# A change to a kernel

A Trainium2 kernel in Tile. Each change is traced through the code before it is run; then its result is given, and at the end why.

## The inputs

From the reference program:

~~~python
D_MODEL = 1024
BATCH = 1
SEQ = 512
DEPTH = 1
HEAD_DIM = 128
HEADS_PER_GROUP = 4
DILATION_GROUPS = ((128, 1), (512, 4), (2048, 16))
N_GROUPS = 3
ATT_WIDTH = HEADS_PER_GROUP * HEAD_DIM
QKV_WIDTH = N_GROUPS * ATT_WIDTH
BAND_BLOCK = 128
LRU_WIDTH = D_MODEL
LRU_BLOCKS = 16
LRU_BLOCK_DIM = LRU_WIDTH // LRU_BLOCKS
CONV_WIDTH = 4
LRU_C = 8.0
N_BRANCHES = 2
NORM_EPS = 1e-6
NEG_INF = -1e30
SPLIT_SIZES = (QKV_WIDTH, QKV_WIDTH, QKV_WIDTH, ATT_WIDTH, LRU_WIDTH, LRU_WIDTH, N_BRANCHES * D_MODEL)
IN_WIDTH = 3 * QKV_WIDTH + ATT_WIDTH + 2 * LRU_WIDTH + N_BRANCHES * D_MODEL
DEPTH_2 = 2
HEAD_DIM_2 = 64
GM_GROUPS = 4
GM_CHUNK = 128
GM_WIDTH = GM_GROUPS * HEAD_DIM_2
DA_HEADS = 4
DA_QK_DIM = HEAD_DIM_2 // 2
DA_V_DIM = HEAD_DIM_2
DA_QK_WIDTH = DA_HEADS * 2 * DA_QK_DIM
DA_WIDTH = DA_HEADS * DA_V_DIM
NSA_HEADS = 8
NSA_KV_GROUPS = 2
NSA_WIDTH = NSA_HEADS * HEAD_DIM_2
NSA_KV_WIDTH = NSA_KV_GROUPS * HEAD_DIM_2
CMP_LEN = 32
CMP_STRIDE = 16
SLC_LEN = 64
def setup_inputs(seed=0):
    out = dict(first_inputs(seed))
    for name, value in second_inputs(seed + 1).items():
        if name != "x":
            out[name + "_2"] = value
    return out
def setup_inputs(seed=0):
    import zlib
    import numpy as np
    out = dict(_drawn_inputs(seed))
    spreads = {}
    factors = {'b_mod': 4.075,
     'g_pre': 3.17,
     'conv_b': 6.705,
     'b_rg': 64.0,
     'b_ig': 52.069,
     'g_post': 3.913,
     'gm_ln_g_2': 8.0,
     'gm_b_s_2': 2.962,
     'da_lambda_2': 8.0,
     'da_sub_g_2': 6.299,
     'nsa_cmp_pe_2': 48.731}
    for name, (base, spread) in spreads.items():
        noise = np.random.default_rng([zlib.crc32(name.encode()), seed]).standard_normal(out[name].shape)
        drawn = base * np.exp(spread * noise) if base else spread * noise
        out[name] = __import__('jax').numpy.asarray(drawn.astype(out[name].dtype))
    for name, factor in factors.items():
        out[name] = (out[name] * factor).astype(out[name].dtype)
    return out
~~~

## The kernel

This version passes the check below. Parts that the changes do not touch are left out, as marked.

~~~python
import math
import numpy as np
import concourse.bass as bass
import concourse.tile as tile
from concourse import mybir
F32 = mybir.dt.float32
F32R = mybir.dt.float32r
AF = mybir.ActivationFunctionType
ALU = mybir.AluOpType
AX = mybir.AxisListType.X
S = 512
D = 1024
NT = 4
KD = 8
# ... lines 15 to 24 left out
NPC = _o
# ... lines 26 to 34 left out
def make_consts():
# ... lines 36 to 65 left out
    rot = np.zeros((4, 128, S), f)
    for t, half in ((0, 32), (2, 16)):
        inv = f(10000.0) ** (-np.arange(half, dtype=f) / f(half))
        ang = (np.arange(S, dtype=f)[:, None] * inv[None, :]).astype(f)
# ... lines 70 to 76 left out
class Steps(list):
    pass
class TagPool:
    def __init__(self, pool, bufs):
        self.pool, self.bufs = pool, bufs
    def tile(self, shape, dt, name, tag):
        return self.pool.tile(shape, dt, name=name, tag=tag, bufs=self.bufs[tag])
class Norm:
    def __init__(self, P, xs):
        self.P, self.xs = P, xs
        self.parts, self.bc, self.count = {}, {}, [0, 0]
    def begin(self, hf):
        self.sums(hf)
        self.root(hf)
    def finish(self, hf):
        self.begin(hf)
        for c in range(KD):
            self.step(c, hf)
    def chunk(self, c, hf):
        P, nc = self.P, self.P.nc
        sq = P.q()
# ... lines 98 to 101 left out
        if 0 < n < KD - 1:
            nc.gpsimd.tensor_tensor(parts[-1], parts[-1], sq, op=ALU.add)
        else:
            parts.append(sq)
    def sums(self, hf):
        P, nc = self.P, self.P.nc
        ps = self.bc[hf] = P.att()
        parts = self.parts[hf]
        for i, p in enumerate(parts):
            for b in range(2):
                nc.tensor.matmul(ps[:, b:b + 1], p[:, b * 128:(b + 1) * 128], P.ones[:, 0:1], start=(i == 0 and b == 0),
                                 stop=(i == len(parts) - 1 and b == 1))
    def root(self, hf, dst=None):
        P, nc = self.P, self.P.nc
        st, r = P.t(2), P.t(2)
        nc.vector.tensor_scalar(st, self.bc[hf][:, 0:2], 1.0 / D, EPS, op0=ALU.mult, op1=ALU.add)
        nc.gpsimd.tensor_tensor(r, st, P.mhalf.to_broadcast([128, 2]), op=ALU.pow)
        dg = P.q()
        nc.vector.tensor_tensor(dg.rearrange("p (a b) -> p a b", a=2),
                                P.ident[:, None, :].to_broadcast([128, 2, 128]),
                                r[:, :, None].to_broadcast([128, 2, 128]), op=ALU.mult)
        self.bc[hf] = P.att()[:, 0:256] if dst is None else dst
        nc.tensor.matmul(self.bc[hf], P.ones, dg, start=True, stop=True)
class NormMod(Norm):
    def __init__(self, P, xs, a, b):
# ... lines 127 to 151 stand in the diff
        self.gp, self.nxt = gp, nxt
    def step(self, c, hf):
        P, nc = self.P, self.P.nc
        hs = slice(hf * 256, (hf + 1) * 256)
        t = self.xs[c][:, hs]
        nc.vector.scalar_tensor_tensor(t, t, self.gp[:, c:c + 1], self.bc[hf], op0=ALU.mult, op1=ALU.mult)
        nc.vector.tensor_add(P.x[c][:, hs], P.x[c][:, hs], t)
        self.nxt.chunk(c, hf)
class NormFinal(Norm):
    def __init__(self, P):
        super().__init__(P, P.x)
        self.scaled = []
    def chunk(self, c, hf):
        super().chunk(c, hf)
        if hf:
            if c % 2 == 0:
                self.scaled.append(self.P.s(shape=(128, 2, 256)))
            self.P.nc.scalar.activation(self.scaled[-1][:, c % 2], self.xs[c][:, 256:512], AF.Copy,
                                        scale=self.P.col("final_g", c))
    def step(self, c, hf):
        P, nc = self.P, self.P.nc
        hs = slice(hf * 256, (hf + 1) * 256)
        if hf == 0:
            t = P.q()
            nc.vector.scalar_tensor_tensor(t, self.xs[c][:, hs], P.col("final_g", c), self.bc[hf], op0=ALU.mult,
                                           op1=ALU.mult)
            nc.sync.dma_start(P.out[c * 128:(c + 1) * 128, hs], t)
            return
        t = self.scaled[c // 2]
        if c > 5:
            nc.vector.tensor_mul(t[:, c % 2], t[:, c % 2], self.bc[hf])
            nc.sync.dma_start(P.out[c * 128:(c + 1) * 128, hs], t[:, c % 2])
        elif c % 2:
            nc.vector.tensor_tensor(t, t, self.bc[hf][:, None, :].to_broadcast([128, 2, 256]), op=ALU.mult)
            nc.sync.dma_start(P.out[(c - 1) * 128:(c + 1) * 128, hs].rearrange("(a p) n -> p a n", a=2), t)
class Prog:
    def __init__(self, tc, A, out):
        self.tc, self.nc, self.A, self.out = tc, tc.nc, A, out
        self.uid = 0
        self.bg, self.fg = [], []
        self.flip = 0
        self.hold = (0, None)
        self.later = []
    def nm(self, p):
        self.uid += 1
        return f"{p}{self.uid}"
    def s(self, dt=F32, shape=(128, 512)):
        return self.sp.tile(list(shape), dt, name=self.nm("s"), tag="s")
    def sm(self, shape=(128, 1280), dt=F32):
        return self.sp.tile(list(shape), dt, name=self.nm("sm"), tag="sm")
    def pT(self, shape=(128, 1280), dt=F32):
        return self.sp.tile(list(shape), dt, name=self.nm("pT"), tag="pT")
    def q(self, dt=F32, shape=(128, 256)):
        return self.sp.tile(list(shape), dt, name=self.nm("q"), tag="q")
    def t(self, n=8):
        return self.tp.tile([128, n], F32, name=self.nm("t"), tag="t")
    def acc(self):
        return self.pa.tile([128, 512], F32, name=self.nm("acc"), tag="acc")
    def att(self):
        return self.pt.tile([128, 512], F32, name=self.nm("att"), tag="att")
    def col(self, name, i=0, n=1):
        o = PC[name] + i
        return self.pc[:, o:o + n]
    def k(self, name, n, o=0):
        return self.cc[:, CC[name] + o:CC[name] + o + n]
    def evac(self, out, ps):
        self.flip ^= 1
        if self.flip:
            self.nc.scalar.activation(out, ps, AF.Copy)
        else:
            self.nc.vector.tensor_copy(out, ps)
    def tick(self, n=1):
        for _ in range(2):
            if self.fg:
                self.fg.pop(0)()
        for _ in range(n):
# ... lines 228 to 232 left out
    def catch_up(self):
        for _ in range(3):
            if self.later:
                self.later.pop(0)()
    def pipeline(self, units, offs, dense=(), every=1, start=0, pin=()):
        dense = list(dense)
        for step in range(len(units) + max(offs)):
# ... lines 240 to 243 left out
            for st, off in enumerate(offs):
# ... lines 245 to 254 left out
    def wload(self, pieces, kc, w):
        raw = self.wp.tile([128, kc, w], F32, name=self.nm("raw"), tag="raw")
        for c, ap in pieces:
            wd = ap.shape[1]
            self.nc.sync.dma_start(raw[:, :, c:c + wd], ap.rearrange("(k p) n -> p k n", p=128))
        return raw
    def split(self, src, hi, lo):
        n, ins = self.hold
        if n:
            self.hold = (n - 1, ins)
            with self.tc.issue_after(ins[0]), self.tc.issue_after(ins[1]):
                self.nc.scalar.activation(hi, src, AF.Copy)
                self.nc.vector.tensor_sub(lo, src, hi.bitcast(F32))
            return
        self.nc.scalar.activation(hi, src, AF.Copy)
        self.nc.vector.tensor_sub(lo, src, hi.bitcast(F32))
    def wsplit(self, src, shape):
        hi = self.wp.tile(shape, F32R, name=self.nm("hi"), tag="hi")
        lo = self.wp.tile(shape, F32R, name=self.nm("lo"), tag="lo")
        h, l = hi, lo
        if len(src.shape) == 4:
            h = hi.rearrange("p k (a b) -> p k a b", a=src.shape[2])
            l = lo.rearrange("p k (a b) -> p k a b", a=src.shape[2])
        self.split(src, h, l)
        return hi, lo
    def mm3(self, ps, hi, lo, xh, xl, kc):
        mm = self.nc.tensor.matmul
        for k in range(kc):
            mm(ps, hi[:, k, :], xh[k], start=(k == 0), stop=False)
        for k in range(kc):
            mm(ps, lo[:, k, :], xh[k], start=False, stop=False)
        for k in range(kc):
            self.last_mm = mm(ps, hi[:, k, :], xl[k], start=False, stop=(k == kc - 1)).ins
    def stepsF(self, pieces, w, kc, xh, xl, cb, view=None, att=()):
        st = {}
        def load():
            st["raw"] = self.wload(pieces, kc, w)
        def step(m):
            if not st:
                load()
            raw = st["raw"]
            src = raw[:, :, m * 128:(m + 1) * 128] if view is None else view(raw, m)
            hi, lo = self.wsplit(src, [128, kc, 128])
            ps = self.att() if m in att else self.acc()
            self.mm3(ps, hi, lo, xh, xl, kc)
# ... lines 300 to 303 left out
        out.load = load
# ... lines 305 to 308 left out
    def stepsT(self, pieces, w, xh, xl, cb, att=()):
        mm = self.nc.tensor.matmul
        st = {}
        def load():
            st["raw"] = self.wload(pieces, KD, w)
        def step(tb):
            if not st:
                load()
            if tb == 0:
                raw = st["raw"]
                st["ws"] = [self.wsplit(raw[:, 4 * a:4 * a + 4, :], [128, 4, w]) for a in range(2)]
            ws = st["ws"]
            ps = (self.att() if tb in [0] else self.acc())[:, 0:w]
            ts = slice(tb * 128, (tb + 1) * 128)
            for i, (x, part) in enumerate(((xh, 0), (xh, 1), (xl, 0))):
# ... lines 324 to 330 left out
        out.load = load
# ... lines 332 to 335 left out
    def head_loads(self, i):
        l, s = divmod(i, 3)
        if s == 1:
            w = self.A["w_in_2"][l]
            aps = w[:, 512:768], w[:, 768:1024]
        else:
            aps = self.A["ffn_w_gate_2"][l, s // 2][:, 0:256], self.A["ffn_w_up_2"][l, s // 2][:, 0:256]
        return [lambda ap=ap: self.wload([(0, ap)], KD, 256) for ap in aps]
    def head_prep(self, loads, alloc=None):
        self.pre = {}
        raws = {}
        def one(n):
            if n < 2:
                raws[n] = loads[n]()
            src = raws[n % 2][:, :, (n // 2) * 128:(n // 2 + 1) * 128]
            if alloc is None:
                hi, lo = self.wsplit(src, [128, KD, 128])
                parts = [lambda k: hi[:, k, :], lambda k: lo[:, k, :]]
            else:
                parts = []
                for get in alloc[2 * n:2 * n + 2]:
                    w = 4 if get == self.s else KD
                    parts.append([get(shape=(128, w, 128), dt=F32R) for _ in range(KD // w)])
                hi, lo = ([t[k // (KD // len(t))][:, k % (KD // len(t)), :] for k in range(KD)] for t in parts)
                if len(parts[0]) == len(parts[1]) == 1:
                    self.split(src, parts[0][0], parts[1][0])
                else:
                    for a in range(2):
                        h, l = (t[a] if len(t) == 2 else t[0][:, a * 4:a * 4 + 4, :] for t in parts)
                        self.split(src[:, a * 4:a * 4 + 4, :], h, l)
                parts = [hi.__getitem__, lo.__getitem__]
            self.pre[n] = parts
        return [lambda n=n: one(n) for n in (0, 2, 1, 3)]
    def head_half(self, hf, xh, xl, hooks={}):
        mm = self.nc.tensor.matmul
        if hf == 0:
            self.done = [(*parts, self.acc() if n % 2 == 0 else self.att()) for n, parts in sorted(self.pre.items())]
        hs = slice(hf * 256, (hf + 1) * 256)
# ... lines 374 to 384 left out
    def head(self, cbs, xh, xl):
        self.head_half(1, xh, xl)
        for cb, (_, _, ps) in zip(cbs, self.done):
            cb(ps)
# ... lines 389 to 391 left out
    def tail(self, loads, xh, xl, upd, norm, steps=False, prep=None, wide={}, fill={}):
        mm = self.nc.tensor.matmul
        ws = []
        def product(c, hf):
            hs = slice(hf * 256, (hf + 1) * 256)
            if c in wide:
                hi, lo, ah, al = wide[c]
                ah, al = ([t[:, hs] for t in a] for a in (ah, al))
            else:
# ... lines 401 to 403 left out
                cs = slice((c % 2) * 128, (c % 2 + 1) * 128)
                hi, lo = ([t[:, k, cs] for k in range(4)] for t in ws[c // 2])
                ah, al = xh[hf], xl[hf]
# ... lines 407 to 419 left out
        nxt = getattr(norm, "nxt", None)
# ... lines 421 to 471 left out
    def mod_tasks(self, w_ap, cs, bias, dst):
        nc = self.nc
        st = {}
        def piece(k):
            def f():
                if k == 0:
                    st["acc"] = self.ap_.tile([128, 1024], F32, name=self.nm("macc"), tag="macc")
                raw = self.ap_.tile([128, 1024], F32, name=self.nm("mraw"), tag="mraw")
                nc.sync.dma_start(raw, w_ap[k * 128:(k + 1) * 128, :])
                if k == 0:
                    nc.vector.tensor_scalar(st["acc"], raw, cs[:, 0:1], None, op0=ALU.mult)
                else:
                    nc.vector.scalar_tensor_tensor(st["acc"], raw, cs[:, k:k + 1], st["acc"],
                                                   op0=ALU.mult, op1=ALU.add)
            return f
        def fin():
            acc = st["acc"]
            t = self.ap_.tile([128, 1024], F32, name=self.nm("mraw"), tag="mraw")
# ... lines 490 to 508 left out
    def run(self):
        tc = self.tc
        with tc.tile_pool(name="cst", bufs=1) as self.cp, \
             tc.tile_pool(name="wts", bufs=1) as wp, \
             tc.tile_pool(name="ada", bufs=1) as ap_, \
             tc.tile_pool(name="tiny", bufs=24) as self.tp, \
             tc.tile_pool(name="work", bufs=1) as sp, \
             tc.tile_pool(name="dram", bufs=1, space=bass.MemoryType.DRAM) as self.dp, \
             tc.tile_pool(name="pacc", bufs=2, space=bass.MemoryType.PSUM) as self.pa, \
             tc.tile_pool(name="patt", bufs=6, space=bass.MemoryType.PSUM) as self.pt:
# ... lines 519 to 526 left out
    def setup(self):
        nc, A, cp = self.nc, self.A, self.cp
        self.pc = cp.tile([128, NPC], F32, name="pc")
# ... lines 530 to 542 left out
        self.cs = cp.tile([128, 16], F32, name="cs")
# ... lines 544 to 552 left out
    def first_norm(self):
        nc, A, mm = self.nc, self.A, self.nc.tensor.matmul
# ... lines 555 to 564 left out
        ps = self.att()
# ... lines 566 to 570 left out
        for _ in range(1):
# ... lines 572 to 585 left out
        hh, hl = [], []
        W = A["w_in"][0][:, 0:3072].rearrange("r (t g c) -> r t g c", t=2, g=3)[:, :, :, 0:128]
        raws, parts, cols, st, sums = [], [], {}, {}, {}
        done = [self.acc() if n < 2 else self.att() for n in range(6)]
        def weights(c):
            if c % 2 == 0:
                raws.append(self.wp.tile([128, 2, 2, 3, 128], F32, name=self.nm("raw"), tag="raw"))
                pair = [self.wp.tile([128, 2, 2, 2, 128], F32R, name=self.nm(n), tag=n) for n in ("hi", "lo")]
# ... lines 594 to 610 left out
        def modulation(c):
            acc = [None, None]
            apart = []
            for a in range(2):
                raw = (self.sm, self.pT)[(c * 2 + a) % 2]((128, 4, 2, 128))
# ... lines 616 to 654 left out
        last = None
        for c in range(KD + 1):
            if c < KD:
                last = modulation(c)
# ... lines 659 to 682 left out
    def block1(self):
        nc, A = self.nc, self.A
# ... lines 685 to 688 left out
        hh, hl = self.first_norm()
# ... lines 690 to 761 left out
        def gate(store):
# ... lines 763 to 801 left out
        prep = self.head_prep(self.head_loads(0), [self.sm] * 3 + [self.pT] * 2 + [self.s] * 3)
        wide = {}
        def widen(p, alloc):
            raw = self.wload([(0, wo[:, p * 256:p * 256 + 256])], KD, 256)
# ... lines 806 to 824 left out
        def last(c, hs, ps):
            if c < 4:
                nc.vector.tensor_add(outs[c][:, hs], outs[c][:, hs], ps)
            else:
                if hs.start == 0:
                    outs.append(self.s())
                nc.scalar.activation(outs[c][:, hs], ps, AF.Copy)
# ... lines 832 to 835 left out
        self.tail(ws, self.halves(mh[4:8]), self.halves(ml[4:8]), last, NormPost(self, outs, gp, self.h), prep=(),
                  wide=wide, fill={n: prep[i] for i, n in enumerate((2, 4, 5, 6))})
    def units1(self, j, qk, v, sga, oa):
# ... lines 839 to 842 left out
        def unit(i):
# ... lines 844 to 846 left out
            qs = slice(i * 128, (i + 1) * 128)
# ... lines 848 to 852 left out
            def score():
                sm = u["p"] = self.sm()
                mx = self.t(4)
                off = 0
                for g, kb, ng, mask in segs:
                    ps = self.att()[:, 0:ng]
                    nc.tensor.matmul(ps, qk[g][0][:, qs], qk[g][1][:, kb * 128:kb * 128 + ng], start=True, stop=True)
                    nc.vector.tensor_tensor_reduce(sm[:, off:off + ng], ps, mask, scale=sc, scalar=BIG, op0=ALU.add,
# ... lines 861 to 864 left out
                nc.scalar.activation(sm[:, 0:tot], sm[:, 0:tot], AF.Exp, bias=mn, scale=-1.0, accum_out=l)
                nc.vector.reciprocal(r, l)
                nc.gpsimd.tensor_scalar(sm[:, 0:tot], sm[:, 0:tot], r, 1.0, op0=ALU.mult, op1=ALU.mult)
            def trans():
                pT = u["pT"] = self.pT()
                for b0 in range(0, nb, 4):
                    b1 = min(b0 + 4, nb)
                    tp = self.att()
# ... lines 873 to 875 left out
                    self.evac(pT[:, b0 * 128:b1 * 128], tp[:, 0:(b1 - b0) * 128])
            def pv():
                if i == 0:
                    sh["o"] = self.att()
                b = 0
                for g, kb, ng, _ in segs:
                    for kk in range(kb, kb + ng // 128):
                        o = (kk % 2) * 256 + jj * 128
                        nc.tensor.matmul(sh["o"][:, qs], v[g][kk // 2][:, o:o + 128],
                                         u["pT"][:, b * 128:(b + 1) * 128], start=(b == 0), stop=(b == nb - 1))
                        b += 1
                if i == NT - 1:
                    o = self.s()
                    nc.vector.tensor_mul(o, sh["o"], sga[j])
                    oa.append(o)
            return [score, trans, pv]
        return [unit(i) for i in range(NT)]
    def lru_params(self):
        nc, A = self.nc, self.A
# ... lines 895 to 919 left out
        for w in ("w_rg", "w_ig"):
            src = A[w][0].rearrange("(c e) i j -> e i c j", e=2)
            bd = []
            for a in range(2):
                t = self.s(shape=(128, 4, 128))
# ... lines 925 to 928 left out
            self.bd.append(bd)
    def conv(self, c, ps):
        nc = self.nc
        u, y = self.s(), self.s()
        nc.scalar.activation(u, ps, AF.Copy)
        nc.scalar.activation(y, ps, AF.Identity, bias=self.col("conv_b", c), scale=self.col("conv_w", c))
        for j in range(1, 4):
            nc.vector.scalar_tensor_tensor(y[:, j:], u[:, 0:S - j], self.col("conv_w", j * 8 + c), y[:, j:],
                                           op0=ALU.mult, op1=ALU.add)
        return y
    def lru(self, p, us, sg, yh, yl):
# ... lines 940 to 942 left out
        def gates(m):
            c = p * 2 + m
            d = st[m]
            if m == 0:
                pair["s2"] = self.sm((128, 2, 512))
            pr, pi = self.att(), self.att()
            nc.tensor.matmul(pr, self.bd[0][c], us[m], start=True, stop=True)
            nc.tensor.matmul(pi, self.bd[1][c], us[m], start=True, stop=True)
            tr, ti, ex = pair["s2"][:, m, :], self.s(), self.s()
            nc.scalar.activation(tr, pr, AF.Tanh, bias=self.hb[:, c:c + 1], scale=0.5)
            nc.scalar.activation(ti, pi, AF.Tanh, bias=self.hb[:, 8 + c:9 + c], scale=0.5)
            nc.scalar.activation(ex, tr, AF.Exp, bias=self.sp4[:, c:c + 1], scale=self.sp4[:, c:c + 1])
            nc.scalar.activation(tr, tr, AF.Tanh, bias=self.sp2[:, c:c + 1], scale=self.sp2[:, c:c + 1])
# ... lines 956 to 958 left out
            nc.vector.scalar_tensor_tensor(d["q"], d["q"], 4.0, ex, op0=ALU.subtract, op1=ALU.mult)
            d["a"] = ex
            nc.gpsimd.tensor_scalar(ex, d["q"], -0.5, -1.0, op0=ALU.mult, op1=ALU.add)
        def root():
            pair["sq"] = self.pT((128, 2, 512))
            nc.scalar.activation(pair["sq"], pair["s2"], AF.Sqrt)
# ... lines 965 to 967 left out
            nc.vector.scalar_tensor_tensor(xin, xin, 1.0, us[m], op0=ALU.add, op1=ALU.mult)
            nc.vector.tensor_tensor(q, q, pair["sq"][:, m, :], op=ALU.mult)
            nc.vector.tensor_mul(xin, xin, q)
            nc.vector.tensor_tensor_scan(q, d["a"], xin, 0.0, op0=ALU.mult, op1=ALU.add)
            nc.vector.tensor_tensor(q, q, sg[m], op=ALU.mult)
        def out(m):
            h = st[m]["q"]
            if p * 2 + m in (2, 3, 4):
                h2 = (self.sm if p == 1 else self.pT)((128, 2, 512), F32R)
                hi, lo = h2[:, 0, :], h2[:, 1, :]
            else:
                hi, lo = self.s(F32R), self.s(F32R)
            nc.scalar.activation(hi, h, AF.Copy, scale=-0.125)
            nc.vector.scalar_tensor_tensor(lo, h, -0.125, hi.bitcast(F32), op0=ALU.mult, op1=ALU.subtract)
            yh.append(hi)
            yl.append(lo)
        return [lambda: gates(0), lambda: gates(1), root, lambda: scan(0), lambda: scan(1), lambda: out(0),
                lambda: out(1)]
    def layer_norm_spec(self, i):
        nc = self.nc
        l, s = divmod(i, 3)
        md = [self.modcol(3 + 9 * l + 3 * s + j) for j in range(3)]
        der = self.cp.tile([128, 16], F32, name=f"der{i}", tag="dern", bufs=2)
        nc.vector.scalar_tensor_tensor(der[:, 0:8], md[1], 1.0, self.col("norm_g", l * 24 + s * 8, 8),
                                       op0=ALU.add, op1=ALU.mult)
        nc.vector.tensor_scalar(der[:, 8:16], md[2], 1.0 if s == 1 else 0.25, None, op0=ALU.mult)
# ... lines 994 to 999 stand in the diff
            x = self.x[c][:, hs]
            self.nc.vector.scalar_tensor_tensor(x, ps, gate[:, c:c + 1], x, op0=ALU.mult, op1=ALU.add)
        return f
    def layer(self, l):
        nc, A = self.nc, self.A
        if l == 0:
            self.bg += self.ada_tasks(1)
        self.pr = self.cp.tile([128, NPR], F32, name=f"pr{l}", tag="pr")
        nc.sync.dma_start(self.pr, A["prow"][l].partition_broadcast(128))
        for s in range(3):
            h = self.h
            if s == 2:
                self.flush()
# ... lines 1013 to 1018 stand in the diff
    def ffn(self, l, s, hh, hl, gate, nxt):
        nc, A = self.nc, self.A
        wg, wu, wd = (A[f"ffn_w_{n}_2"][l, s // 2] for n in ("gate", "up", "down"))
        upd = self.upd(gate)
        full = slice(0, S)
        def act(pg, pu, last):
            t = self.s()
            nc.scalar.activation(t, pg, AF.Tanh, scale=0.5)
            nc.vector.scalar_tensor_tensor(t, t, 1.0, pg, op0=ALU.add, op1=ALU.mult)
            nc.vector.tensor_mul(t, t, pu)
            if last is None:
                hi, lo = self.s(F32R), self.s(F32R)
            else:
                a2 = (self.sm if last < 3 else self.pT)((128, 2, 512), F32R)
                hi, lo = a2[:, 0, :], a2[:, 1, :]
            self.split(t, hi, lo)
            return hi, lo
        i = 3 * l + s + 1
        for f0, f1 in ((0, 6), (6, 12), (12, 18), (18, 22)):
            aa = []
            for f in range(f0, f1, 2):
                cs = slice(f * 128, (f + 2) * 128)
                if f == 0:
                    got = []
                    self.head([got.append] * 4, hh, hl)
                else:
                    rg = self.wload([(0, wg[:, cs])], KD, 256)
                    ru = self.wload([(0, wu[:, cs])], KD, 256)
                for m in range(2):
                    if f == 0:
                        ps = got[2 * m:2 * m + 2]
                    else:
                        ps = []
                        for r in (rg, ru):
                            hi, lo = self.wsplit(r[:, :, m * 128:(m + 1) * 128], [128, KD, 128])
                            p = self.acc() if r is rg else self.att()
                            self.mm3(p, hi, lo, hh, hl, KD)
                            ps.append(p)
                            self.tick(2 if r is ru else 1)
                    aa.append(act(*ps, f + m - 18 if f0 == 18 else None))
            ah, al = [a[0] for a in aa], [a[1] for a in aa]
            if f1 < 22:
                for p in range(4):
                    self.linF([(0, wd[f0 * 128:f1 * 128, p * 256:(p + 1) * 256])], 256, f1 - f0, ah, al,
                              lambda m, ps: upd(p * 2 + m, full, ps))
            else:
                prep = None
                if i < 6:
# ... lines 1067 to 1072 stand in the diff
            self.nc.sync.dma_start(r[j], self.A["rot"][2 * i + j])
        return r
    def rope(self, ps, hd, cs, out, then):
        nc = self.nc
        hi, lo, x = self.s(F32R), self.s(F32R), self.s()
        nc.scalar.activation(hi, ps, AF.Copy)
        nc.vector.tensor_sub(lo, ps, hi.bitcast(F32))
        nc.vector.tensor_mul(x, ps, cs[0])
        def products():
            p2 = self.att()
            turn = self.turn[hd]
            nc.tensor.matmul(p2, turn, hi, start=True, stop=False)
            nc.tensor.matmul(p2, turn, lo, start=False, stop=True)
            nc.vector.tensor_mul(out, p2, cs[1])
        def total():
            nc.vector.tensor_tensor(out, out, x, op=ALU.add)
            then()
        self.later += [products, total]
    def mix(self, l, hh, hl, gate, nxt):
        nc, A = self.nc, self.A
        W = A["w_in_2"][l]
        self.flip = 1
        wo = A["w_out_2"][l]
        lam_init = 0.8 - 0.6 * math.exp(-0.3 * l)
        G = {}
        turns = self.cp.tile([128, 256], F32R, name=f"turn{l}", tag="turn")
        self.turn = {}
        for i, hd in enumerate((32, 64)):
            self.turn[hd] = turns[:, i * 128:(i + 1) * 128]
# ... lines 1102 to 1104 left out
        ada = lambda tag: lambda: self.ap_.tile([128, 2, 512], F32, name=self.nm("st"), tag=tag)
        two = (128, 2, 512)
        dq = [ada("mraw")(), ada("mraw")(), ada("macc")(), [self.s() for _ in range(2)]]
        dk = [self.pT(two), self.pT(two), self.sm(two), [self.s() for _ in range(2)]]
        def stack(ps, j, dst, order):
            t = self.s()
            def spread():
                hi, lo = self.s(F32R), self.s(F32R)
                nc.scalar.activation(hi, t, AF.Copy)
                nc.vector.tensor_sub(lo, t, hi.bitcast(F32))
                dr = [self.dp.tile([128, 512], F32, name=self.nm("dr")) for _ in range(2)]
                for d, part in zip(dr, (hi, lo)):
                    nc.sync.dma_start(d, part.bitcast(F32))
                for a in range(2):
                    d = dst[2 * j + a]
                    for n, o in enumerate(order):
                        rows = slice(n * 32, n * 32 + 32)
# ... lines 1122 to 1130 left out
        def lin_t(o, part, cb, att=()):
            def both(tb, ps):
                cb(tb, ps[:, 0:256])
                nc.scalar.activation(gt[:, tb, part * 6:part * 6 + 6], ps[:, 256:262], AF.Tanh, scale=0.5)
            return self.stepsT([(128 * j, W[:, o[j]:o[j] + 128]) for j in range(2)] +
                               [(256, W[:, 2560 + part * 6:2566 + part * 6])], 262, hh, hl, both, att)
        def put(dst):
            return lambda tb, ps: nc.scalar.activation(dst[tb // 2][:, (tb % 2) * 256:(tb % 2) * 256 + 256], ps,
                                                       AF.Copy)
        d_c = self.stepsF([(0, W[:, 1792:2048])], 256, KD, hh, hl, lambda m, ps: G.update({m: self.im2col(l, m, ps)}),
                          att=[0, 1])
        d_d = lin_t((1024, 1152), 0, put(dv), ())
        d_c.load()
        d_d.load()
        self.head([lambda ps, n=n: stack(ps, n // 2, (dq, dk)[n % 2], ((0, 1, 0), (0, 0, 1))[n % 2]) for n in range(4)],
                  hh, hl)
# ... lines 1147 to 1152 left out
        y0 = [self.s() for _ in range(NT)]
# ... lines 1154 to 1159 left out
        half = slice(0, 64), slice(64, 128)
        def keys(ps):
            t = self.s()
            def parts():
                kk, lo = [self.s(F32R), self.s(F32R)], [self.s(F32R), self.s(F32R)]
                for g in range(2):
                    nc.gpsimd.memset(lo[g][half[1 - g], :].bitcast(F32), 0.0)
                    for a in (g, 1 - g):
                        nc.scalar.activation(kk[g][half[a], :], t[half[g], :], AF.Copy)
                    nc.vector.tensor_sub(lo[g][half[g], :], t[half[g], :], kk[g][half[g], :].bitcast(F32))
                kt.append((kk, lo))
            self.rope(ps, 64, st["cs"], t, parts)
        def queries(ps):
            t = self.s()
            def parts():
                if len(qt) < 3:
                    q2 = self.ap_.tile([128, 2, 512], F32R, name=self.nm("st"), tag=("mraw", "mraw", "macc")[len(qt)])
# ... lines 1177 to 1179 left out
                for g in range(2):
                    hi = qq[g][half[g], :]
                    nc.scalar.activation(hi, t[half[g], :], AF.Copy)
                    nc.vector.tensor_sub(qq[g][half[1 - g], :], t[half[g], :], hi.bitcast(F32))
                qt.append(qq)
                qn.append(t)
            self.rope(ps, 64, st["cs"], t, parts)
        def rot64():
            st["cs"] = self.rot(0)
        def scales():
            nc.vector.tensor_scalar(gt, gt, 1.0, 0.5, op0=ALU.add, op1=ALU.mult)
        d_k = self.stepsF([(0, W[:, 2048:2176]), (128, W[:, 2304:2432])], 256, KD, hh, hl, lambda m, ps: keys(ps))
        d_q = [self.stepsF([(0, W[:, 1280 + jp * 128:1408 + jp * 128]), (128, W[:, 1536 + jp * 128:1664 + jp * 128])],
                           256, KD, hh, hl, lambda m, ps: queries(ps),
                           view=lambda raw, m: raw.rearrange("p k (g j d) -> p k j g d", g=2, j=2)[:, :, m])
# ... lines 1195 to 1198 left out
        c0, c1, s0, s1, m0, m1 = gm
        vt.extend([self.s(), self.s()])
        dense = [v[0], v[1], v[2], u[0], u[1], v[3], (u[2], c0), (ck[0], ws, c1), u[3], d_v[0], ck[1], (cv[0], s0, rot64), (d_v[1], ck[2], s1), (d_v[2], m0), cv[1], d_v[3], (d_k[0], ck[3], scales), (d_k[1], m1, ck[4]), (d_q[0][0], cv[2]), d_q[0][1], d_q[1][0], (d_q[1][1], cv[3])]
# ... lines 1202 to 1208 left out
        for c in range(4):
            ps = self.att()
# ... lines 1211 to 1213 left out
            nc.scalar.activation(hi, ps, AF.Copy)
            nc.vector.tensor_sub(lo, ps, hi.bitcast(F32))
            yh.append(hi)
            yl.append(lo)
        while self.later:
            self.catch_up()
        upd = self.upd(gate)
        def wload2(p):
            raw = self.wp.tile([128, 4, 256], F32, name=self.nm("raw"), tag="raw")
            for g in range(2):
                nc.sync.dma_start(raw[g * 64:(g + 1) * 64, :, :],
                                  wo[512 + g * 256:768 + g * 256, p * 256:(p + 1) * 256]
                                  .rearrange("(j d) n -> d j n", j=4))
            return raw
        def d_out(p):
            return self.stepsF([(0, wo[0:512, p * 256:(p + 1) * 256])], 256, 4, yh[0:4], yl[0:4],
                               lambda m, ps: upd(p * 2 + m, slice(0, S), ps))
        zh, zl = ([[None] * 4 for _ in range(2)] for _ in range(2))
# ... lines 1232 to 1235 left out
        last = self.tail([lambda p=p: wload2(p) for p in range(4)], zh, zl, upd, nxt, steps=True)
        dense = [f for p in range(4) for f in d_out(p)]
        self.pipeline(units, [0, 3, 2], dense + [None] * 5 + last[0:8], 1, start=2)
        for f in last[8:]:
            f()
    def im2col(self, l, kv, ps):
        nc = self.nc
        g4 = self.sm((128, 16, 2, 31))
# ... lines 1244 to 1253 left out
    def compress(self, l, kv, gf, kb, vb):
        nc, A = self.nc, self.A
# ... lines 1256 to 1259 left out
        def first(a):
# ... lines 1261 to 1263 left out
            raw = self.wload([(0, w1[a * 1024:(a + 1) * 1024, :])], KD, 256)
# ... lines 1265 to 1274 left out
        def turn():
# ... lines 1276 to 1279 left out
            hs = st["hs"] = self.q(shape=(128, 2, 62))
            nc.vector.tensor_copy(hs, tp[:, 0:124].rearrange("p (m c) -> p m c", m=2))
        def keys():
            hs = st["hs"]
# ... lines 1284 to 1296 left out
        def values():
            hs = st["hs"]
# ... lines 1299 to 1342 left out
            nc.vector.tensor_copy(u["pT"].rearrange("p i j q -> p (i j q)"), tp)
        return [score, turn, u]
    def nsa_units(self, i, qt, kt, vt, vb, gt, cm, yh, yl):
# ... lines 1346 to 1351 left out
        def gate(br):
# ... lines 1353 to 1359 left out
        def unit(br, g):
# ... lines 1361 to 1381 left out
            def turn():
                pts = sh.setdefault(g, [])
                pts.clear()
                for b in range(i + 1):
# ... lines 1386 to 1389 left out
                    if b % 2 == 0:
                        pT = (self.sm, self.pT)[g]((128, 2, 512))
# ... lines 1392 to 1420 left out
    def diff_lambda(self, l, lam_init):
# ... lines 1422 to 1425 left out
        s2 = self.t(2)
        nc.vector.tensor_reduce(s2, pr, axis=AX, op=ALU.add)
# ... lines 1428 to 1433 left out
    def diff_units(self, l, i, dq, dk, dv, nlam, lam_init, y):
# ... lines 1435 to 1440 left out
        def unit(h):
# ... lines 1442 to 1472 left out
                    nc.tensor.matmul(o[:, h * 64:(h + 1) * 64], u["pT"][:, b * 128:(b + 1) * 128],
                                     dv[b // 2][:, c:c + 64], start=(b == 0), stop=(b == i))
            def stat():
# ... lines 1476 to 1480 left out
                ms = self.t(4)
# ... lines 1482 to 1504 left out
        nc.scalar.activation(t, t, AF.Tanh, scale=math.sqrt(2.0 / math.pi))
        nc.vector.scalar_tensor_tensor(out, t, 1.0, out, op0=ALU.add, op1=ALU.mult)
    def gmlp(self, l, lin_t, y0):
        nc, A = self.nc, self.A
# ... lines 1509 to 1537 left out
        def scale(a):
# ... lines 1539 to 1559 left out
def kernel(**inputs):
    import concourse.bacc as bacc
    from concourse.bass_utils import run_bass_kernel_spmd
    I = {k: np.ascontiguousarray(v) for k, v in inputs.items()}
# ... lines 1564 to 1573 left out
    A, arrays = {}, {}
    for k, v in host.items():
        arrays["in_" + k] = v
        A[k] = nc.dram_tensor("in_" + k, v.shape, mybir.dt.from_np(v.dtype), kind="ExternalInput").ap()
# ... lines 1578 to 1582 left out
~~~

## The check

Each version is built for the chip and then run in the instruction-level simulator with its race detector on. The run must end, and the outputs must be finite and agree with the reference within bounds. A version can fail by a data race, a semaphore race, a deadlock, NaN or inf, wrong values, a read of memory that it has not written, or a refusal by the build. The simulator fills memory that was never written with NaN and refuses most reads of bytes that still belong to an earlier tile. Tile gives a tile its slot at its first write; tiles of one tag take their slots in the order in which the code first writes them, while other ready work may be reordered; a deadlock over slots is found when the kernel is built. The race detector takes semaphore waits and drains, with what follows from them, as order. Queue order serves between TensorE's matmuls and transposes, except in the row-tile case below; on another engine it does not order a compute instruction's write after an earlier compute instruction's read, whatever the distance. It also counts as data races, when nothing orders them, two engines on one PSUM bank and 32-partition quadrant, reads included; two matmuls from different row tiles of one tiling mode into one bank and quadrant; and two Pool instructions in which different Q7 cores both read or both write the same 16 partitions, the cores being counted from each operand's start partition. A wait on an engine's compute instruction covers its earlier compute instructions. Most reads of SBUF or PSUM bytes last written under another tensor's name are refused, padding included.

## Change 1, to the kernel above

~~~diff
--- before.py
+++ after.py
@@ -127,25 +127,73 @@
         super().__init__(P, xs)
         self.a, self.b = a, b
         self.hh, self.hl = [], []
+        self.keep, self.raw = False, []
     def step(self, c, hf):
         P, nc = self.P, self.P.nc
         hs = slice(hf * 256, (hf + 1) * 256)
         if hf == 0:
             self.hh.append(P.s(F32R))
             self.hl.append(P.s(F32R))
-        t = P.q()
+            if self.keep:
+                self.raw.append(P.s())
+        t = self.raw[c][:, hs] if self.keep else P.q()
         hi, lo = self.hh[c][:, hs], self.hl[c][:, hs]
         b = self.b[:, c:c + 1]
         nc.vector.scalar_tensor_tensor(t, self.xs[c][:, hs], self.a[:, c:c + 1], self.bc[hf], op0=ALU.mult,
                                        op1=ALU.mult)
         if c in (1, 4, 6):
-            nc.scalar.activation(t, t, AF.Identity, bias=b)
-            nc.scalar.activation(hi, t, AF.Copy)
-            nc.gpsimd.tensor_tensor(lo, t, hi.bitcast(F32), op=ALU.subtract)
+            u = P.q() if self.keep else t
+            nc.scalar.activation(u, t, AF.Identity, bias=b)
+            nc.scalar.activation(hi, u, AF.Copy)
+            nc.gpsimd.tensor_tensor(lo, u, hi.bitcast(F32), op=ALU.subtract)
         else:
             i0 = nc.scalar.activation(hi, t, AF.Identity, bias=b)
             i1 = nc.vector.scalar_tensor_tensor(lo, t, b, hi.bitcast(F32), op0=ALU.add, op1=ALU.subtract)
             self.last_ins = (i0.ins, i1.ins)
+class Forms:
+    def __init__(self, P, h):
+        self.P, self.h = P, h
+        l, r = slice(0, 256), slice(256, 512)
+        self.l, self.r = l, r
+        self.b11 = [[t[:, l] for t in a[0:4]] for a in (h.hh, h.hl)]
+        self.b21 = [[t[:, l] for t in a[4:8]] for a in (h.hh, h.hl)]
+        self.b22 = [[t[:, r] for t in a[4:8]] for a in (h.hh, h.hl)]
+    def sums(self):
+        P, h, l, r = self.P, self.h, self.l, self.r
+        nc = P.nc
+        b = h.b
+        db = P.t(4)
+        nc.vector.tensor_tensor(db, b[:, 4:8], b[:, 0:4], op=ALU.subtract)
+        self.t2, self.t3, self.t4 = ([[], []] for _ in range(3))
+        four = [None, None]
+        for k in range(4):
+            t1, t2 = h.raw[k], h.raw[k + 4]
+            b2 = b[:, k + 4:k + 5]
+            x23 = [P.s(F32R) for _ in range(2)]
+            if k % 2 == 0:
+                four = [P.s(F32R) for _ in range(2)]
+            nc.vector.tensor_tensor(t1[:, l], t1[:, l], t1[:, r], op=ALU.subtract)
+            nc.vector.scalar_tensor_tensor(t1[:, r], t2[:, r], db[:, k:k + 1], t1[:, r], op0=ALU.add, op1=ALU.subtract)
+            nc.vector.scalar_tensor_tensor(t2[:, r], t2[:, r], b2, t1[:, l], op0=ALU.add, op1=ALU.add)
+            nc.vector.scalar_tensor_tensor(t2[:, l], t2[:, r], b2, t2[:, l], op0=ALU.subtract, op1=ALU.subtract)
+            hi, lo = (x[:, l] for x in x23)
+            nc.scalar.activation(hi, t2[:, r], AF.Copy, scale=-1.0)
+            nc.vector.scalar_tensor_tensor(lo, t2[:, r], -1.0, hi.bitcast(F32), op0=ALU.mult, op1=ALU.subtract)
+            self.t2[0].append(hi)
+            self.t2[1].append(lo)
+            hi, lo = (x[:, r] for x in x23)
+            P.split(t1[:, r], hi, lo)
+            self.t3[0].append(hi)
+            self.t3[1].append(lo)
+            hi, lo = (x[:, (k % 2) * 256:(k % 2) * 256 + 256] for x in four)
+            P.split(t2[:, l], hi, lo)
+            self.t4[0].append(hi)
+            self.t4[1].append(lo)
+    def over(self):
+        P, h = self.P, self.h
+        self.t1 = [[t[:, self.r] for t in a[0:4]] for a in (h.hh, h.hl)]
+        for k in range(4):
+            P.split(h.raw[k][:, self.l], self.t1[0][k], self.t1[1][k])
 class NormPost(Norm):
     def __init__(self, P, outs, gp, nxt):
         super().__init__(P, outs)
@@ -994,6 +1042,7 @@
         nm = NormMod(self, self.x, der[:, 0:8], md[0])
         nm.i = i
         nm.gate = der[:, 8:16]
+        nm.keep = s != 1 and i > 0
         return nm
     def upd(self, gate):
         def f(c, hs, ps):
@@ -1013,6 +1062,8 @@
             nxt = self.layer_norm_spec(3 * l + s + 1) if 3 * l + s < 5 else NormFinal(self)
             if s == 1:
                 self.mix(l, h.hh, h.hl, h.gate, nxt)
+            elif h.keep:
+                self.ffn7(l, s, h, nxt)
             else:
                 self.ffn(l, s, h.hh, h.hl, h.gate, nxt)
             self.h = nxt
@@ -1067,6 +1118,152 @@
                     prep = self.head_prep(self.head_loads(i), [self.s] * 8)
                 self.tail([lambda p=p: self.wload([(0, wd[f0 * 128:f1 * 128, p * 256:(p + 1) * 256])], 4, 256)
                            for p in range(4)], self.halves(ah), self.halves(al), upd, nxt, prep=prep)
+    def piece(self, ap, kc):
+        self.turns = (getattr(self, "turns", -1) + 1) % 3
+        raw = self.ap_.tile([128, 4, 256], F32, name=self.nm("pc"), tag=("mraw", "mraw", "macc")[self.turns])[:, 0:kc, :]
+        self.nc.sync.dma_start(raw, ap.rearrange("(k p) n -> p k n", p=128))
+        return raw
+    def ffn7(self, l, s, h, nxt):
+        nc, A = self.nc, self.A
+        wg, wu, wd = (A[f"ffn_w_{n}_2"][l, s // 2] for n in ("gate", "up", "down"))
+        hh, hl = h.hh, h.hl
+        upd = self.upd(h.gate)
+        full = slice(0, S)
+        mm = nc.tensor.matmul
+        forms = Forms(self, h)
+        nth = [0]
+        def a_tiles():
+            out = []
+            for _ in range(2):
+                pool = (self.sm, self.pT, self.sm, self.pT, self.sm)[nth[0] % 5]
+                nth[0] += 1
+                out.append(pool((128, 2, 2, 256), F32R))
+            return out
+        def act(pg, pu, dst, f):
+            t = self.s()
+            nc.scalar.activation(t, pg, AF.Tanh, scale=0.5)
+            nc.vector.scalar_tensor_tensor(t, t, 1.0, pg, op0=ALU.add, op1=ALU.mult)
+            nc.vector.tensor_mul(t, t, pu)
+            self.split(t.rearrange("p (a n) -> p a n", a=2), dst[0][:, :, f, :], dst[1][:, :, f, :])
+        def load(f):
+            cs = slice(f * 128, f * 128 + 256)
+            return (self.wload([(0, wg[:, cs])], KD, 256), self.piece(wu[0:512, cs], 4), self.piece(wu[512:1024, cs], 4))
+        def both(w4):
+            hi, lo = (self.wp.tile([128, 4, 256], F32R, name=self.nm(n), tag=n) for n in ("hi", "lo"))
+            self.split(w4, hi, lo)
+            return hi, lo
+        def prod(ps, w, x, first, last=True):
+            hi, lo = w
+            for f in range(2):
+                cs = slice(f * 128, f * 128 + 128)
+                o = ps[:, f * 256:(f + 1) * 256]
+                for i, (a, b) in enumerate(((hi, x[0]), (lo, x[0]), (hi, x[1]))):
+                    for k in range(4):
+                        mm(o, a[:, k, cs], b[k], start=(first and f == i == k == 0), stop=(last and i == 2 and k == 3),
+                           skip_group_check=True)
+        class Pair:
+            pass
+        def begin(f):
+            u = Pair()
+            u.raw, u.p21, u.p22 = load(f)
+            u.a = self.acc()
+            prod(u.a, both(u.raw[:, 0:4, :]), forms.b11, True)
+            u.s1 = self.s()
+            nc.scalar.activation(u.s1, u.a, AF.Copy)
+            b = self.att()
+            prod(b, both(u.raw[:, 4:8, :]), forms.b21, True)
+            nc.vector.tensor_add(u.s1, u.s1, b)
+            return u
+        def rest(u, dst):
+            a11, a12 = u.raw[:, 0:4, :], u.raw[:, 4:8, :]
+            s1 = [self.s(shape=(128, 2, 256)) for _ in range(2)]
+            for i in range(2):
+                nc.vector.tensor_add(s1[i], u.p21[:, 2 * i:2 * i + 2, :], u.p22[:, 2 * i:2 * i + 2, :])
+            nc.vector.tensor_add(u.p21, u.p21, a11)
+            for i in range(2):
+                nc.vector.tensor_add(a11[:, 2 * i:2 * i + 2, :], a11[:, 2 * i:2 * i + 2, :], s1[i])
+            prod(u.a, both(a11), forms.t2, False)
+            s2 = self.s()
+            nc.scalar.activation(s2, u.a, AF.Copy)
+            c = self.att()
+            hi, lo = (self.wp.tile([128, 4, 256], F32R, name=self.nm(n), tag=n) for n in ("hi", "lo"))
+            for i in range(2):
+                self.split(s1[i], hi[:, 2 * i:2 * i + 2, :], lo[:, 2 * i:2 * i + 2, :])
+            prod(c, (hi, lo), forms.t1, True)
+            s5 = self.s()
+            nc.scalar.activation(s5, c, AF.Copy)
+            prod(u.a, both(u.p21), forms.t3, False)
+            s3 = self.s()
+            nc.scalar.activation(s3, u.a, AF.Copy)
+            nc.vector.tensor_add(a12, a12, a11)
+            prod(c, both(a12), forms.b22, False)
+            nc.vector.tensor_add(s3, s3, s5)
+            nc.vector.tensor_add(s2, s2, c)
+            prod(u.a, both(u.p22), forms.t4, False)
+            for hf, (g, up) in enumerate(((u.s1, u.a), (s2, s3))):
+                t = self.s()
+                nc.scalar.activation(t, g, AF.Tanh, scale=0.5)
+                nc.vector.scalar_tensor_tensor(t, t, 1.0, g, op0=ALU.add, op1=ALU.mult)
+                nc.vector.tensor_mul(t, t, up)
+                hi, lo = (d[:, hf].rearrange("p f n -> p (f n)") for d in dst)
+                nc.scalar.activation(hi, t, AF.Copy, scale=-1.0)
+                nc.vector.scalar_tensor_tensor(lo, t, -1.0, hi.bitcast(F32), op0=ALU.mult, op1=ALU.subtract)
+        def down(f0, f1, aa):
+            kc = f1 - f0
+            for p in range(4):
+                raw = self.piece(wd[f0 * 128:f1 * 128, p * 256:(p + 1) * 256], kc)
+                hi, lo = (self.wp.tile([128, 4, 256], F32R, name=self.nm(n), tag=n)[:, 0:kc, :] for n in ("hi", "lo"))
+                self.split(raw, hi, lo)
+                for m in range(2):
+                    cs = slice(m * 128, m * 128 + 128)
+                    ps = self.att()
+                    for i, (w, x) in enumerate(((hi, 0), (lo, 0), (hi, 1))):
+                        for k in range(kc):
+                            mm(ps.rearrange("p (a n) -> p a n", a=2), w[:, k, cs], aa[k // 2][x][:, :, k % 2, :],
+                               start=(i == k == 0), stop=(i == 2 and k == kc - 1))
+                    upd(p * 2 + m, full, ps)
+        got = []
+        self.head([got.append] * 4, hh, hl)
+        aa = [a_tiles()]
+        for m in range(2):
+            act(*got[2 * m:2 * m + 2], aa[0], m)
+        forms.sums()
+        cs = slice(256, 512)
+        rg = self.wload([(0, wg[:, cs])], KD, 256)
+        ru = [self.piece(wu[a * 512:a * 512 + 512, cs], 4) for a in range(2)]
+        aa.append(a_tiles())
+        for m in range(2):
+            ms = slice(m * 128, m * 128 + 128)
+            ps = []
+            for r in range(2):
+                hi, lo = (self.wp.tile([128, KD, 128], F32R, name=self.nm(n), tag=n) for n in ("hi", "lo"))
+                if r == 0:
+                    self.split(rg[:, :, ms], hi, lo)
+                else:
+                    for a in range(2):
+                        self.split(ru[a][:, :, ms], hi[:, 4 * a:4 * a + 4, :], lo[:, 4 * a:4 * a + 4, :])
+                p = self.acc() if r == 0 else self.att()
+                self.mm3(p, hi, lo, hh, hl, KD)
+                ps.append(p)
+            act(*ps, aa[1], m)
+        forms.over()
+        u = begin(4)
+        down(0, 4, aa)
+        i = 3 * l + s + 1
+        for f0, f1 in ((4, 8), (8, 12), (12, 16), (16, 18), (18, 22)):
+            aa = []
+            for f in range(f0, f1, 2):
+                aa.append(a_tiles())
+                rest(u, aa[-1])
+                u = begin(f + 2) if f + 2 < 22 else None
+            if f1 < 22:
+                down(f0, f1, aa)
+        prep = None
+        if i < 6:
+            prep = self.head_prep(self.head_loads(i), [self.s] * 8)
+        ah, al = ([[aa[k // 2][x][:, hf, k % 2, :] for k in range(4)] for hf in range(2)] for x in range(2))
+        self.tail([lambda p=p: self.piece(wd[18 * 128:22 * 128, p * 256:(p + 1) * 256], 4) for p in range(4)], ah, al, upd,
+                  nxt, prep=prep)
     def rot(self, i):
         r = [self.s(), self.s()]
         for j in range(2):
~~~

### Trace

1. Hunks in order.
- `NormMod`: adds `keep`, `raw`. With `keep`, `t` goes into 8 extra tag-"s" tiles (`P.s()`, [128,512] F32) and stays free of the bias; chunks 1, 4, 6 take a `q` tile `u`.
- `Forms`: views `b11`, `b21`, `b22` of `hh`/`hl`. `sums()` works in place in `raw` and takes 12 F32R "s" tiles and one "t" tile. `over()` rewrites the right halves of `hh/hl[0:4]`.
- `layer_norm_spec`: `keep` holds for i = 2, 3, 5.
- `layer`: those three go to `ffn7`.
- `piece`: [128,4,256] F32 tiles on tags mraw, mraw, macc.
- `ffn7`: Winograd products in acc and att banks; tags raw, hi, lo, s, sm, pT.

2. Is the algebra right? Write X11 = t1[l]+b1, X12 = t1[r]+b1, X21 = t2[l]+b2, X22 = t2[r]+b2; A11, A12 are the gate weights' K halves, A21, A22 the up weights'.
- After the four DVE lines: t1[l] = X11−X12, t1[r] = X22−X12, t2[r] = X22+X11−X12 = T2, t2[l] = T2−b2−t2[l] = T2−X21.
- The forms are `t1` = X11−X12, `t2` = −T2, `t3` = X22−X12, `t4` = T2−X21.
- `u.s1` = A11X11+A12X21 is the left gate.
- With S1 = A21+A22, `a11` becomes A11+S1 and `p21` becomes A21+A11. Winograd's form uses S2 = S1−A11, so the plus sign needs a direct test.
- `s2` = A11X11 − (A11+S1)T2 = −A11(X22−X12) − S1·T2.
- c ends as S1(X11−X12) + (A12+A11+S1)X22.
- s2+c: the S1 terms give S1(−T2+X11−X12+X22) = 0. The remainder is −A11X22+A11X12+A11X22+A12X22 = A11X12+A12X22, the right gate with the correct sign.
- `u.a` after `t3`: −A11(X22−X12) − S1T2 + (A21+A11)(X22−X12) = A21(X22−X12) − S1T2.
- `s3`+`s5` = A21(X22−X12) − S1X22 = −A21X12 − A22X22, the negated right up.
- Final `u.a`: A21(X22−X12−T2) − A22T2 + A22T2 − A22X21 = −A21X11 − A22X21, the negated left up.
- Both ups are negated, and `scale=-1.0` with `lo = -t - hi` restores the sign. The identity holds exactly.

3. Do the start flags keep the sums? In `prod`, `start=(first and f == i == k == 0)` fires once per bank. The Trainium skill, "PSUM — Partial Sum Buffer", states that the first flag clears the bits of the whole bank on the quadrants written, and that groups on disjoint columns then overwrite where bits are clear. Columns 256:512 (f=1) are overwritten at k=0, i=0 and added to afterwards. Later `prod(u.a, ..., False)` calls find all 512 bits set and accumulate. ScalarE reads between them leave the bits alone, and the same page allows a synchronised mid-group read. `skip_group_check=True` stands on these matmuls; its definition is not among the printed lines. In `down`, each `ps` is fresh with `start=(i == k == 0)`, and the [128,2,256] output is 512 contiguous fp32, one bank.

4. Layouts. `u.s1` columns are (f, token of the half). `d[:, hf].rearrange("p f n -> p (f n)")` on a (hf, f, n) tile is contiguous and matches. `act` writes `dst[:, :, f, :]` as (hf, n). `down` reads `aa[k // 2][x][:, :, k % 2, :]` as (hf, n), the token order `upd` expects. For (16,18), kc=2, k//2=0, and `aa` has one pair. `load(20)` reads columns 2560:2816, ending at 22·128.

5. Who writes `raw` before `sums`? `step(c, hf)` for both halves. `self.head` reads the right halves of all `hh`, so every step is traced before it. `over()` rewrites `hh[0:4][:, r]` after the last `mm3` read of whole `hh`; same tile names, so Tile tracks that write after those reads.

6. Operand legality. `tensor_add(u.s1, u.s1, b)`, `tensor_add(s2, s2, c)` and `tensor_mul(t, t, up)` each take at most one PSUM input. In `Forms` and `ffn7`, `lo` is written by DVE as F32R, `hi` by ScalarE, and read with `.bitcast(F32)` as F32. No GpSimd instruction gains a PSUM operand. DMAs in `piece` are F32 to F32 from the sync queue, with no cast. One point remains: `a11` and `p21` are F32 and reach TensorE only through `both`, so operand dtypes agree.

7. PSUM slots. acc has 2 slots, att 6. `head` holds 2 acc and 2 att, released by `act`. `rest(u)` ends `u.a` before `begin(f + 2)`, so at most two acc tiles overlap. During `down(0, 4, aa)` one acc stays live while `down` uses att. Within `rest`, att holds only `c`. No PSUM slot waits on a later instruction.

8. sm and pT slots. `a_tiles` cycles sm, pT, sm, pT, sm. Calls 0–3 give sm, pT, sm, pT; 4–7 sm, sm, pT, sm; 8–11 pT, sm, sm, pT; 12–15 sm, pT, sm, sm; 16–17 pT, sm; 18–21 pT, sm, sm, pT. The peak is 3 sm and 2 pT per group, each group but the last released by `down`. `head_prep` in `block1` holds 3 sm and 2 pT together, which shows those counts exist. A tile is 4096 B per partition, under the 5120 B default.

9. mraw and macc slots. `mix` holds two mraw and one macc at once, so at least those exist. Starting with `turns` = 0: `ru` takes turns 0, 1 (mraw, mraw) and is consumed by the splits. `begin(4)` takes p21 on turn 2 (macc) and p22 on turn 0 (mraw), both live until `rest`. `down(0, 4)` then takes turns 1, 2, 0, 1. Turn 1 gets the second mraw. Turn 2, at p=1, is a macc tile while `u.p21` holds macc.

10. Can that macc tile get a slot? `u.p21` is written first in code order, so it holds its slot. Its release needs `rest(u)`, including `both(u.p21)`, which writes hi/lo tiles traced after the hi/lo tiles of `down` p=1..3. Same-tag tiles are first written in code order, so those wait for `down` p=1's `hi`, whose split reads the macc piece. With one macc slot this is a cycle. In the printed passing code macc never has two live tiles (`st["acc"]`, `dq[2]`, `q2`), and the three-way rotation presumes 2+1. The `bufs` map is in lines 519–526, left out.

11. The start value shifts the clash without removing it. For any rotation, p21 and p22 hold two of three consecutive turns, and `down`'s four pieces cover all turns. If they are macc and mraw, `down` reaches a macc turn. If both are mraw, `down` p=0 takes macc, and p=1 needs a third mraw. The first `ffn7` (i=2) starts at turn 0, as traced in step 9. With a second macc slot the clash of step 10 would not arise there.

12. Tag "s" at peak: 16 `hh/hl`, 8 `raw`, 12 forms, 8 `head_prep` tiles earlier, plus working tiles, about 36 or more at 2 KiB. Its slot count is also in the omitted lines, so this total cannot be judged; a shortage would also be a slot deadlock.

13. Weighing. Algebra, flags, layouts and operands close. The piece rotation holds two tiles across `down`, which needs every turn, and the printed code supports only 2 mraw plus 1 macc. The cycle of step 10 is independent of schedule and is found at build time, ahead of any run fault. Pressure on "s" points the same way. The forecast is a deadlock, with a pass left open if the unseen slot counts are larger.

Verdict before the run: it deadlocks (chance of passing: 22 in 100).

### Result

The version deadlocked.

~~~text
DeadlockException: Deadlock detected!
Tile pc2409_12516 (needed by I-12517, InstDMACopy from kernel.py::1124) is waiting for a slot of tag 'macc' of pool 'ada' (bufs=1); all of that tag's slots are held by pc2395_12417.
Tile der4_15747 (needed by I-15748, InstTensorScalarPtr from kernel.py::1039) is waiting for a slot of tag 'dern' of pool 'cst' (bufs=2); all of that tag's slots are held by der2_8730, der3_12100.
Tile raw2474_13031 (needed by I-13032, InstDMACopy from kernel.py::307) is waiting for a slot of tag 'raw' of pool 'wts' (bufs=2); all of that tag's slots are held by raw2394_12415, raw2444_12791.
Tile pc2419_12584 (needed by I-12585, InstDMACopy from kernel.py::1124) is waiting for a slot of tag 'mraw' of pool 'ada' (bufs=2); all of that tag's slots are held by pc2396_12419, pc2414_12550.
If the tiles on a line above must be live at the same time, raise bufs= for their tag or give some of them another tag.
  line 1776, in kernel: with tile.TileContext(nc) as tc:
~~~

## Trying a fix

Steps 9 and 10 found it: `pc2409` is the turn-2 piece of `down` at p=1, and `pc2395` is `u.p21`, the holder of the only macc slot. `pc2396` is `u.p22`. `down` must stay on the one turn that `begin` left free.

~~~diff
--- before.py
+++ after.py
@@ -1213,4 +1213,5 @@
             for p in range(4):
                 raw = self.piece(wd[f0 * 128:f1 * 128, p * 256:(p + 1) * 256], kc)
+                self.turns -= 1
                 hi, lo = (self.wp.tile([128, 4, 256], F32R, name=self.nm(n), tag=n)[:, 0:kc, :] for n in ("hi", "lo"))
                 self.split(raw, hi, lo)
~~~

After `begin` the held pieces have turns t-1 and t. Stepping back makes all four pieces of `down` take turn t+1, the third slot, and each is released by its own split. The next `begin` continues at t+1, so its second piece takes a slot that `rest` freed. A turn of -1 still wraps to 0. No space is added. Left open are the unseen counts of tag "s" and the left-out `tail`, plus any race or wrong value hidden behind the build failure. Chance of passing: 71 in 100.

The patched version passed the check.

The run confirms that taking one turn back after each piece of `down` closes the slot cycle, and the version passed the check; it was not run on a chip. The patch cures the fault, and the load ahead in `begin` stays across `down`. The four pieces of one `down` now share the one slot that `begin` leaves free, so each load waits for the split of the piece before it.

## Why change 1 failed

The deciding rule is Tile's: tiles of one tag are first written in the order in which the code writes them, within the slot counts that the message states. The other tags on its lines likely follow from the same stall. Before the change, the printed `macc` users (`st["acc"]`, `dq[2]`, `q2`) take one tile at a time, and none is held across a loop that draws from a rotation over these tags.

On a chip. The build stops while the instructions are being ordered, so no program exists and nothing reaches a chip.

The trace in hindsight. Steps 9 and 10 decided it, and both hold. The one-slot count of `macc` rested on left-out lines and was inferred; the message confirms 1 macc and 2 mraw.

Step 11 holds in its second case too: with turns 0 and 1 held, `down` would take turns 2, 0, 1, 2, and its p=1 would need a third mraw.

Step 12 miscounts one item: `head_prep` with `[self.s] * 8` takes two tiles of tag "s" for each of the eight entries, so 16 tiles and not 8. The verdict did not rest on that number. The step's doubt over tag "s" rested on left-out counts. The patched version keeps that use of "s" unchanged and passed, so it was no second fault. The pass also supports steps 2 and 3, in the simulator only, and step 8, when the kernel is built.

To carry over. When a prefetch takes tiles from a rotation over tags and holds them across another loop that draws from the same rotation, list each tag's live tiles against its bufs. Then check whether the holder's release needs a tile that is written, in code order, after the waiting one.
